# A change to a kernel

A Trainium2 kernel in Tile for eight cores. Each change is traced through the code before it is run; then its result is given, and at the end why.

## The inputs

From the reference program:

~~~python
D_MODEL = 2048
BATCH = 1
SEQ = 256
DEPTH = 1
CHUNK = 64
GLA_HEADS = 4
GLA_V = D_MODEL // 2
GLA_DV = GLA_V // GLA_HEADS
GLA_DK = GLA_DV // 2
GLA_QK = GLA_HEADS * GLA_DK
GLA_LOWRANK = 16
GLA_TAU = 16.0
CONV_WIDTH = D_MODEL // 2
CONV_K = 3
D_FF = 11 * D_MODEL // 4
EPS = 1e-6
SPLITS = (GLA_QK, GLA_QK, GLA_V, GLA_V, GLA_LOWRANK,
          CONV_WIDTH, CONV_WIDTH, CONV_WIDTH, D_MODEL, D_MODEL)
N_IN = sum(SPLITS)
kernel_name = "hybrid_gla_shortconv_convffn_adaln"
_drawn_inputs = setup_float32
def setup_float32(seed: int = 0) -> dict:
    key = jax.random.key(0)
    ks = jax.random.split(key, 16)
    nrm = lambda k, shape, scale: jax.random.normal(k, shape, jnp.float32) * scale
    return {
        "x": nrm(ks[0], (BATCH, SEQ, D_MODEL), 1.0),
        "c": nrm(ks[1], (BATCH, D_MODEL), 1.0),
        "w_ada": nrm(ks[2], (DEPTH, D_MODEL, 6 * D_MODEL), 0.5 * D_MODEL ** -0.5),
        "b_ada": nrm(ks[3], (DEPTH, 6 * D_MODEL), 0.01),
        "norm_g": 1.0 + nrm(ks[4], (DEPTH, 4, D_MODEL), 0.05),
        "w_in": nrm(ks[5], (DEPTH, D_MODEL, N_IN), D_MODEL ** -0.5),
        "w_a2": nrm(ks[6], (DEPTH, GLA_LOWRANK, GLA_QK), GLA_LOWRANK ** -0.5),
        "b_a2": nrm(ks[7], (DEPTH, GLA_QK), 0.1),
        "gla_norm_g": 1.0 + nrm(ks[8], (DEPTH, GLA_DV), 0.05),
        "w_out_gla": nrm(ks[9], (DEPTH, GLA_V, D_MODEL), GLA_V ** -0.5),
        "conv_mix_w": nrm(ks[10], (DEPTH, CONV_K, CONV_WIDTH), 0.5),
        "w_out_conv": nrm(ks[11], (DEPTH, CONV_WIDTH, D_MODEL), CONV_WIDTH ** -0.5),
        "w_o": nrm(ks[12], (DEPTH, D_MODEL, D_MODEL), D_MODEL ** -0.5),
        "w_up": nrm(ks[13], (DEPTH, D_MODEL, 2 * D_FF), D_MODEL ** -0.5),
        "ffn_conv_w": nrm(ks[14], (DEPTH, CONV_K, D_FF), 0.5),
        "w_down": nrm(ks[15], (DEPTH, D_FF, D_MODEL), D_FF ** -0.5),
    }
def setup_float32(seed=0):
    import zlib
    import numpy as np
    out = dict(_drawn_inputs(seed))
    spreads = {}
    factors = {'b_ada': 3.39, 'b_a2': 7.13, 'gla_norm_g': 7.474}
    for name, (base, spread) in spreads.items():
        noise = np.random.default_rng([zlib.crc32(name.encode()), seed]).standard_normal(out[name].shape)
        drawn = base * np.exp(spread * noise) if base else spread * noise
        out[name] = __import__('jax').numpy.asarray(drawn.astype(out[name].dtype))
    for name, factor in factors.items():
        out[name] = (out[name] * factor).astype(out[name].dtype)
    return out
def setup_inputs():
    return {k: jnp.asarray(v).astype(jnp.bfloat16) for k, v in setup_float32(0).items()}
~~~

## The kernel

This version passes the check below. Parts that the changes do not touch are left out, as marked.

~~~python
import numpy as np
import ml_dtypes
from concourse import bass, mybir
from concourse.expressions import smax
AF = mybir.ActivationFunctionType
OP = mybir.AluOpType
BF = mybir.dt.bfloat16
F32 = mybir.dt.float32
ET = mybir.EngineType
EIGHT = ("core_a", "core_b", "hbm")
G = [list(range(8))]
EPS = 1e-6
QS = 128.0 ** -0.25
def input_shard_spec():
    return {
        "w_out_gla": (None, None, EIGHT),
        "w_out_conv": (None, None, EIGHT),
        "w_o": (None, EIGHT, None),
        "w_down": (None, EIGHT, None),
        "ffn_conv_w": (None, None, EIGHT),
    }
def _consts():
    c = np.zeros((128, 393), np.float32)
    c[:, 0:128] = np.eye(128)
    s = np.arange(128)
    c[:, 128:256] = ((s[:, None] > s[None, :]) & (s[:, None] // 64 == s[None, :] // 64)) / 16.0
    c[:, 256:258] = (s[:, None] // 64 == np.arange(2)[None, :]) / 16.0
    c[:, 258:393] = 8 * (s[:, None] % 16) == np.arange(135)[None, :] - 7
    return c.astype(ml_dtypes.bfloat16)
def kernel(tc, ins, outs):
    nc = tc.nc
    out = outs[0]
    V, A, P, T, SP = nc.vector, nc.scalar, nc.gpsimd, nc.tensor, nc.sync
# ... lines 34 to 40 left out
    pid = SP.partition_id()
# ... lines 42 to 47 left out
    DEP = mybir.DependencyInfo(mybir.DependencyClass.Sync, mybir.DependencyReason.DATA)
    loads = []
    def load(o, i, depth=4, after=None):
        d = SP.dma_start(out=o, in_=i)
        if len(loads) >= depth:
            tc.add_manual_dep(d.ins, loads[-depth].ins.name, DEP, reason="in flight")
        if after is not None:
            tc.add_manual_dep(d.ins, after.ins.name, DEP, reason="yield to an exchange")
        loads.append(d)
        return d
    wada = ins["w_ada"][0].rearrange("(t p) n -> p t n", p=128)
# ... lines 59 to 65 left out
    H = (0, 1)
# ... lines 67 to 72 left out
    ):
        cst = sb.tile([128, 393], BF, name="cst")
        btt = sb.tile([128, 128], F32, name="btt")
        Q = sb.tile([16, 128], BF, name="Q")
        P6 = sb.tile([17, 704], BF, name="P6")
        msk = sb.tile([128, 2], F32, name="msk")
        wa2 = sb.tile([17, 128], BF, name="wa2")
        ones = sb.tile([128, 128], BF, name="ones")
        epsT = sb.tile([128, 1], F32, name="epsT")
# ... lines 82 to 85 left out
        A.dma_start(out=Q[:], in_=ins["c"][0].rearrange("(r p) -> r p", p=128))
        A.dma_start(out=cst[:], in_=cst_d[:])
        A.preload_act_table_set("natural_log_exp_and_others")
        bada = ins["b_ada"][0].rearrange("(j n) -> j n", j=6)
        P.dma_start(out=P6[3:9, 0:256], in_=bada[:, bass.ds(pp * 256, 256)])
        P.dma_start(out=P6[13:17, 0:256], in_=ins["norm_g"][0][:, bass.ds(pp * 256, 256)])
        P.dma_start(out=P6[9:12, 0:256], in_=ins["conv_mix_w"][0][:, bass.ds(tp_ * 256, 256)])
        P.dma_start(out=P6[12:13, 0:256], in_=ins["gla_norm_g"][:, :])
        P.dma_start(out=P6[0:3, :], in_=ins["ffn_conv_w"][0])
        P.dma_start(out=msk[:], in_=msk_d[bass.ds(pp, 1)].rearrange("a p m -> (a p) m"))
        P.dma_start(out=wa2[0:16, :], in_=ins["w_a2"][0][:, bass.ds(jp * 128, 128)])
        P.dma_start(out=wa2[16:17, :], in_=ins["b_a2"][:, bass.ds(jp * 128, 128)])
        P.dma_start(out=btt[:], in_=btt_d[:])
        xt = [sb.tile([128, 2048], BF, name=f"xt{h}", tag=f"xt{h}") for h in H]
        ada1 = sb.tile([128, 16, 2, 256], BF, name="ada1", tag="ada")
        wlr = sb.tile([128, 16, 16], BF, name="wlr")
        wza = sb.tile([128, 16, 2, 256], BF, name="wza", tag="za")
        wzb = sb.tile([128, 16, 2, 256], BF, name="wzb", tag="zb")
        wzc = sb.tile([128, 16, 256], BF, name="wzc", tag="zc")
        wz2, wz3, wz1, wga, wgb = wza[:, :, 0], wza[:, :, 1], wzb[:, :, 0], wzb[:, :, 1], wzc
        wout = sb.tile([128, 2, 8, 256], BF, name="wout", tag="wout")
        wob = sb.tile([128, 2, 2048], BF, name="wob", tag="wob")
        xsb = sb.tile([128, 2, 256], BF, name="xsb")
# ... lines 109 to 114 left out
        def winload(t, off, after=None):
            for k in range(0, 16, 4):
                load(t[:, k : k + 4, :], win[:, k : k + 4, bass.ds(off, 256)])
        qt = trp.tile([128, 16], BF, name="qt", tag="tr")
        T.transpose(qt[:], Q[:], ident[0:16, 0:16])
        cT = sb.tile([128, 16], F32, name="cT")
        ec = sb.tile([128, 16], F32, name="ec")
        sc = sb.tile([128, 16, 1], BF, name="sc")
        dg = sb.tile([128, 2, 3, 128], BF, name="dg")
        def silu_c():
            V.tensor_copy(cT[:], qt[:])
            A.activation(ec[:], cT[:], AF.Exp, scale=-1.0)
            V.tensor_scalar(ec[:], ec[:], 1.0, None, OP.add)
            V.reciprocal(ec[:], ec[:])
            V.tensor_tensor(sc[:, :, 0], cT[:], ec[:], OP.mult)
        pT = sb.tile([128, 6, 17], F32, name="pT")
        gm = sb.tile([128, 2], F32, name="gm")
        cw = sb.tile([128, 2, 3], F32, name="cw")
        def params():
            pt = acc.tile([128, 6, 18], BF, name="pt", tag="acc")
            for b in range(6):
                w = 128 if b < 5 else 64
                T.transpose(pt[0:w, b, 0:17], P6[:, 128 * b : 128 * b + w], ident[0:17, 0:17])
            V.tensor_copy(pT[:, 0:5, :], pt[:, 0:5, 0:17])
            V.tensor_copy(pT[0:64, 5, :], pt[0:64, 5, 0:17])
            V.tensor_scalar(gm[:], pT[:, 0:2, 12], msk[:, 0:1], None, OP.mult)
            V.tensor_scalar(cw[:], pT[:, 0:2, 9:12], msk[:, 1:2], None, OP.mult)
        mg1 = sb.tile([128, 8, 4], F32, name="mg1")
        mg2 = sb.tile([128, 256], F32, name="mg2")
        mgb = sb.tile([128, 8, 4], F32, name="mgb")
        mg3 = sb.tile([128, 256], F32, name="mg3")
        og_all = [sb.tile([128, 8, 2, 128], BF, name=f"oga{h}", tag=f"oga{h}") for h in H]
        ypt = [sb.tile([128, 2048], BF, name=f"ypt{h}") for h in H]
        yr = [sb.tile([128, 2048], BF, name=f"yr{h}", tag=f"yr{h}") for h in H]
        h2g = [sb.tile([128, 8, 2, 128], BF, name=f"h2g{h}") for h in H]
        ypt2 = ypt
        def ag(c, sem, dst, src, pat="R p f -> S p R f", **kw):
            inc = c.remote_dma_broadcast_einops(dst, src, remote_sem=sem, repeat=pat, **kw)
            c.wait_inc(sem, inc, acquire=[dst])
        def a2a(c, sem, dst, src):
            inc = c.remote_dma_broadcast_einops(dst, src, remote_sem=sem, rearrange="R (S t) f -> S (R t) f")
            c.wait_inc(sem, inc, acquire=[dst])
        def warm(n):
            wj = gsp.tile([128, 128], F32, name="wj", tag="gs")
            for _ in range(n):
                T.matmul(wj[:], ident, ident, start=True, stop=True)
        def fold(src, name):
            yp = acc.tile([128, 256], F32, name=f"yp{name}", tag="acc")
            for b in range(8):
                T.matmul(yp[:], cst[:, 265 - b : 393 - b], src[:, 256 * b : 256 * b + 256], start=b == 0, stop=b == 7)
            return yp
        hT = sb.tile([128, 16, 256], BF, name="hT", tag="hT")
        def xstat(h):
            junk = sb.tile([128, 2, 1024], BF, name="junk", tag=("st", "junkb")[h])
            rx = sb.tile([128, 2], F32, name="rx", tag=f"rx{h}")
            r = sb.tile([128, 1], F32, name="rsx", tag=f"rsx{h}")
            A.activation(junk[:, 0, :], xt[h][:, 0:1024], AF.Square, accum_out=rx[:, 0:1])
            V.scalar_tensor_tensor(junk[:, 1, :], xt[h][:, 1024:2048], 1.0, xt[h][:, 1024:2048], OP.mult, OP.mult, accum_out=rx[:, 1:2])
            V.tensor_tensor(r[:], rx[:, 0:1], rx[:, 1:2], OP.add)
            A.activation(r[:], r[:], AF.Ln, scale=1.0 / 2048, bias=epsT[:])
            A.activation(r[:], r[:], AF.Exp, scale=-0.5)
            return r
        def xscale(h, r):
            V.tensor_scalar(xt[h][:], xt[h][:], r[:], None, OP.mult)
        def xpose(h, q):
            tp = acc.tile([128, 4, 128], F32, name="tp", tag="acc")
            for b in range(4):
                c = 512 * q + 128 * b
                T.matmul(tp[:, b, :], xt[h][:, c : c + 128], ident, start=True, stop=True)
            eng = A.copy if q % 2 else V.tensor_copy
            eng(hT[:, 4 * q : 4 * q + 4, 128 * h : 128 * h + 128], tp[:])
# ... lines 186 to 190 left out
        mp = [[(gsp, trp)[j].tile([128, 1], F32, name="mp1", tag=("gs", "tr")[j]) for m in range(2)] for j in range(2)]
        def mv1(g):
            for k in range(4 * g, 4 * g + 4):
                for j in range(2):
                    for m in range(2):
                        mm = T.matmul(mp[j][m][:], ada1[:, k, j, 128 * m : 128 * m + 128], sc[:, k], start=k == 0, stop=k == 15)
            return mm
# ... lines 198 to 210 left out
        ) as cc:
            sems = list(cc.sems)
            def matvec(dst, wt):
                for m in range(2):
                    for k in range(16):
                        T.matmul(dst[:, m : m + 1], wt[:, k, 128 * m : 128 * m + 128], sc[:, k], start=k == 0, stop=k == 15)
            mo1 = sb.tile([128, 2, 2], F32, name="mo1")
            bc1 = sb.tile([128, 2], F32, name="bc1")
# ... lines 219 to 230 left out
        ) as cc:
# ... lines 232 to 248 left out
            ada2 = sb.tile([128, 16, 2, 256], BF, name="ada2", tag="ada")
            ada2b = sb.tile([128, 16, 256], BF, name="ada2b", tag="adab")
# ... lines 251 to 256 left out
            for k in range(16):
# ... lines 258 to 260 left out
                else:
                    (P if k in (4, 10) else V).tensor_scalar(hT[:, k, :], hT[:, k, :], a_s, b_s, OP.mult, OP.add)
            def proj(dst, wt, c0):
                for k in range(16):
                    T.matmul(dst, wt[:, k, c0 : c0 + 128], hT[:, k, :], start=k == 0, stop=k == 15)
            def proj2(wt, name):
                zp = acc.tile([128, 2, 256], F32, name=name, tag="acc")
                for m in range(2):
                    proj(zp[:, m, :], wt, 128 * m)
                return zp
            z1 = sb.tile([128, 2, 256], BF, name="z1")
            z2 = sb.tile([128, 2, 256], BF, name="z2")
            ece = sb.tile([128, 4], F32, name="ece")
            kd = sb.tile([128, 2, 128], BF, name="kd")
            vt = sb.tile([128, 2, 2, 128], BF, name="vt")
            st = sb.tile([128, 4, 256], F32, name="st", tag="st")
            stb = sb.tile([128, 4, 256], BF, name="stb")
            u = sb.tile([128, 2, 258], BF, name="u")
            V.memset(u[:, :, 0:2], 0.0)
            sr = sb.tile([128, 2, 256], BF, name="sr")
            cv = sb.tile([128, 2, 256], F32, name="cv")
            sg = sb.tile([128, 2, 2, 256], F32, name="sg")
            lrT = sb.tile([17, 256], BF, name="lrT")
# ... lines 284 to 287 left out
            S = {}
            def sigmoid(t):
                A.activation(t, t, AF.Ln, bias=1.0)
                A.activation(t, t, AF.Exp, scale=-1.0)
            er = sb.tile([128, 2, 256], F32, name="er")
            lrs = sb.tile([128, 2, 16], BF, name="lrs")
            la1 = sb.tile([128, 2, 128], F32, name="la1")
            la = sb.tile([128, 2, 128], BF, name="la")
            zn = sb.tile([128, 2, 128], F32, name="zn")
            dec = sb.tile([128, 2, 128], BF, name="dec")
            sq = sb.tile([128, 2, 256], BF, name="sq")
            og = sb.tile([128, 2, 256], F32, name="og")
            ro = sb.tile([128, 1, 256], F32, name="ro")
            ogb = sb.tile([128, 2, 256], BF, name="ogb")
            hcs = [slice(0, 128), slice(128, 256)]
            def projs(dst, wt, c0, steps={}, cols=slice(0, 256)):
                for k in range(16):
                    T.matmul(dst, wt[:, k, c0 : c0 + 128], hT[:, k, cols], start=k == 0, stop=k == 15)
                    for f in steps.get(k, ()):
                        f()
            z1p = acc.tile([128, 2, 256], F32, name="z1p", tag="acc")
            ktp = trp.tile([128, 2, 128], F32, name="ktp", tag="tr")
            projs(z1p[:, 1, :], wz1, 128)
            A.activation(z1[:, 1, :], z1p[:, 1, :], AF.Copy, scale=QS)
            for h in H:
                lrp = gsp.tile([128, 16], F32, name="lrp", tag="gs")
# ... lines 314 to 316 left out
            def s_lp():
                lp = gsp.tile([16, 2, 128], F32, name="lp", tag="gs")
                for h in H:
                    T.matmul(lp[:, h, :], lrs[:, h, :], ident, start=True, stop=True)
                V.tensor_copy(lrT[0:16, :], lp[:].rearrange("p h t -> p (h t)"))
            def s_zz():
                zz = gsp.tile([128, 2, 128], F32, name="zz", tag="gs")
                for h in H:
                    T.matmul(zz[:, h, :], lrT[:, 128 * h : 128 * h + 128], wa2[:], start=True, stop=True)
                V.tensor_scalar(zn[:], zz[:], 0.0, None, OP.min)
                V.scalar_tensor_tensor(la1[:], zn[:], 2.0, zz[:], OP.mult, OP.subtract)
                A.activation(la1[:], la1[:], AF.Exp)
                A.activation(la1[:], la1[:], AF.Ln, bias=1.0)
                V.tensor_tensor(la[:], zn[:], la1[:], OP.subtract)
            def s_ktp():
                for h in H:
                    T.matmul(ktp[:, h, :], z1[:, 1, 128 * h : 128 * h + 128], ident, start=True, stop=True)
            def s_sf():
                sf = gsp.tile([128, 260], F32, name="sf", tag="gs")
                T.matmul(sf[:, 0:256], cst[:, 128:256], la[:].rearrange("p h d -> p (h d)"), start=True, stop=True)
                for h in H:
                    T.matmul(sf[:, 256 + 2 * h : 258 + 2 * h], la[:, h, :], cst[:, 256:258], start=True, stop=True)
                A.activation(dec[:], sf[:, 0:256].rearrange("p (h d) -> p h d", h=2), AF.Exp)
                A.activation(ece[:], sf[:, 256:260], AF.Exp)
                V.tensor_tensor(kd[:], ktp[:], dec[:], OP.mult)
            projs(z1p[:, 0, :], wz1, 0, {5: [s_lp], 11: [s_zz], 13: [s_ktp]})
            A.activation(z1[:, 0, :], z1p[:, 0, :], AF.Copy, scale=QS)
            z2p = acc.tile([128, 2, 256], F32, name="z2p", tag="acc")
            projs(z2p[:, 0, :], wz2, 0)
            A.copy(z2[:, 0, :], z2p[:, 0, :])
            projs(z2p[:, 1, :], wz2, 128, {3: [s_sf]})
            A.copy(z2[:, 1, :], z2p[:, 1, :])
            vtp = trp.tile([128, 2, 2, 128], F32, name="vtp", tag="tr")
            def s_vt():
                for h in H:
                    for m in range(2):
                        T.matmul(vtp[:, h, m, :], z2[:, m, 128 * h : 128 * h + 128], ident, start=True, stop=True)
                V.tensor_copy(vt[:, 0], vtp[:, 0])
                A.copy(vt[:, 1], vtp[:, 1])
            def s_state(q):
                h, c = q // 2, q % 2
                p = slice(64 * c, 64 * c + 64)
                sp_ = gsp.tile([128, 256], F32, name="sp_", tag="gs")
                T.matmul(sp_[:], kd[p, h, :], vt[p, h].rearrange("p m d -> p (m d)"), start=True, stop=True)
                if q == 0:
                    V.tensor_copy(st[:, q, :], sp_[:])
                else:
                    V.scalar_tensor_tensor(st[:, q, :], st[:, q - 1, :], ece[:, q : q + 1], sp_[:], OP.mult, OP.add)
                A.copy(stb[:, q, :], st[:, q, :])
            z3p = acc.tile([128, 2, 256], F32, name="z3p", tag="acc")
            op = acc.tile([128, 2, 256], F32, name="op", tag="acc")
            def s_op(q):
                for m in range(2):
                    T.matmul(op[:, m, 64 * q : 64 * q + 64], stb[:, q, 128 * m : 128 * m + 128], z1[:, 0, 64 * q : 64 * q + 64], start=True, stop=True)
            projs(z3p[:, 0, :], wz3, 0, {5: [s_vt], 13: [lambda: s_state(0), lambda: s_state(1)]})
            def s_er(m):
                A.activation(er[:, m, :], z3p[:, m, :], AF.Exp, scale=-1.0)
                sigmoid(er[:, m, :])
            def s_sr(m):
                V.scalar_tensor_tensor(sr[:, m, :], z3p[:, m, :], gm[:, m : m + 1], er[:, m, :], OP.mult, OP.mult)
            projs(z3p[:, 1, :], wz3, 128, {3: [lambda: s_state(2)], 6: [lambda: s_state(3), lambda: s_er(0)], 9: [lambda: s_op(0), lambda: s_op(1)]})
            s_er(1)
            s_sr(0)
            V.tensor_tensor(u[:, :, 2:258], z2[:], z3p[:], OP.mult)
            s_sr(1)
            def s_conv():
                cvp = trp.tile([128, 2, 256], F32, name="cvp", tag="tr")
                for m in range(2):
                    for d in range(3):
                        T.matmul(cvp[:, m, :], dg[:, m, d, :], u[:, m, d : d + 256], start=d == 0, stop=d == 2)
                V.scalar_tensor_tensor(cv[:], cvp[:], 1.0 / QS, z1[:], OP.mult, OP.mult)
            def s_sq():
                A.activation(sq[:], op[:], AF.Square)
                V.tensor_tensor(og[:], op[:], sr[:], OP.mult)
            def s_ss():
                ssp = gsp.tile([128, 256], F32, name="ssp", tag="gs")
                for m in range(2):
                    T.matmul(ssp[:], ones[:], sq[:, m, :], start=m == 0, stop=m == 1)
                A.activation(ro[:, 0, :], ssp[:], AF.Ln, scale=1.0 / 256, bias=epsT[:])
                A.activation(ro[:], ro[:], AF.Exp, scale=-0.5)
                for h in H:
                    hc = hcs[h]
                    V.tensor_tensor(og[:, :, hc], og[:, :, hc], ro[:, :, hc].to_broadcast([128, 2, 128]), OP.mult)
                    V.tensor_tensor(ogb[:, :, hc], og[:, :, hc], cv[:, :, hc], OP.add)
                    ag(cc, sems[1 + h], og_all[h][:], ogb[:, :, hc], "R p b t -> S p R b t")
            gpa = acc.tile([128, 2, 256], F32, name="gpa", tag="acc")
            gpb = acc.tile([128, 2, 256], F32, name="gpb", tag="acc")
            projs(gpa[:, 0, :], wga, 0, {0: [lambda: s_op(2), lambda: s_op(3), s_sq], 9: [s_conv], 12: [s_ss]})
            projs(gpa[:, 1, :], wga, 128)
            A.activation(sg[:, 0], gpa[:], AF.Exp, scale=-1.0)
            sigmoid(sg[:, 0])
            def gate_b(h):
                A.activation(sg[:, 1, :, hcs[h]], gpb[:, :, hcs[h]], AF.Exp, scale=-1.0)
                sigmoid(sg[:, 1, :, hcs[h]])
            for m in range(2):
                projs(gpb[:, m, 0:128], wgb, 128 * m, cols=hcs[0])
            gate_b(0)
            projs(gpb[:, 0, 128:256], wgb, 0, cols=hcs[1])
            mT = [sb.tile([128, 2, 128], BF, name=f"mT{h}") for h in H]
            def mixa(h):
                hc = hcs[h]
                for i in range(2):
                    yab = acc.tile([128, 2, 128], F32, name="yab", tag="acc")
                    for m in range(2):
                        for k in range(8):
                            T.matmul(yab[:, m, :], wout[:, i, k, 128 * m : 128 * m + 128], og_all[h][:, 4 * i + k // 2, k % 2, :], start=k == 0, stop=k == 7)
                    V.tensor_tensor(sg[:, i, :, hc], sg[:, i, :, hc], yab[:], OP.mult)
                V.tensor_tensor(mT[h][:], sg[:, 0, :, hc], sg[:, 1, :, hc], OP.add)
            def mixb(h, hooks={}):
                for n in range(4):
                    wp = acc.tile([128, 512], F32, name="wp", tag="acc")
                    for k in range(2):
                        T.matmul(wp[:], mT[h][:, k, :], wob[:, k, 512 * n : 512 * n + 512], start=k == 0, stop=k == 1)
                    if n % 2:
                        V.tensor_copy(ypt[h][:, 512 * n : 512 * n + 512], wp[:])
                    else:
                        A.copy(ypt[h][:, 512 * n : 512 * n + 512], wp[:])
                    if n in hooks:
                        hooks[n]()
                a2a(cc, sems[4 + h], yr[h][:], ypt[h][:])
            x1 = [sb.tile([128, 256], F32, name=f"x1{h}") for h in H]
            def mida(h):
                yp = fold(yr[h], f"y{h}")
                junk = sb.tile([128, 256], BF, name="junk2", tag="junk2")
                ss = sb.tile([128, 1], F32, name=f"ssy{h}")
                A.activation(junk[:], yp[:], AF.Square, accum_out=ss[:])
                S["m", h] = ss, yp
            def rs2(ss, name):
                r = sb.tile([128, 1], F32, name=f"r{name}")
                sp = gsp.tile([128, 1], F32, name=f"sp{name}", tag="gs")
                T.matmul(sp[:], btt[:], ss[:], start=True, stop=True)
                A.activation(r[:], sp[:], AF.Ln, scale=1.0 / 2048, bias=epsT[:])
                A.activation(r[:], r[:], AF.Exp, scale=-0.5)
                return r
            def midq(h):
                S["r", h] = rs2(S["m", h][0], f"y{h}")
            def midr(h):
                V.scalar_tensor_tensor(x1[h][:], S["m", h][1][:], S["r", h][:], mg2[:], OP.mult, OP.mult)
                V.tensor_tensor(x1[h][:], x1[h][:], xsb[:, h, :], OP.add)
            def mids(h):
                junk = sb.tile([128, 256], BF, name="junk2", tag="junk2")
                ss = sb.tile([128, 1], F32, name=f"ssx{h}")
                A.activation(junk[:], x1[h][:], AF.Square, accum_out=ss[:])
                S["x", h] = ss
            def midt(h):
                S["r2", h] = rs2(S["x", h], f"x{h}")
            def midc(h):
                h2 = sb.tile([128, 256], BF, name=f"h2{h}")
                V.tensor_scalar(h2[:], x1[h][:], S["r2", h][:], None, OP.mult)
                tp = trp.tile([128, 2, 128], F32, name="h2p", tag="tr")
                for m in range(2):
                    T.matmul(tp[:, m, :], h2[:, 128 * m : 128 * m + 128], ident, start=True, stop=True)
                h2t = sb.tile([128, 2, 128], BF, name=f"h2t{h}")
                V.tensor_copy(h2t[:].rearrange("p m (b t) -> p m b t", b=8), tp[:].rearrange("p m (t b) -> p m b t", b=8))
                S["h2t", h] = h2t
            def rows(src, n, name):
                hi = sb.tile([128, n, 16], BF, name=f"hi{name}")
                lo = sb.tile([128, n, 16], BF, name=f"lo{name}")
                bc = src.to_broadcast([128, n, 16])
                V.tensor_copy(hi[:], bc)
                V.tensor_tensor(lo[:], bc, hi[:], OP.subtract)
                def go():
                    rp = gsp.tile([16, n, 128], F32, name=f"rp{name}", tag="gs")
                    for i in range(n):
                        T.matmul(rp[:, i, :], hi[:, i, :], ident, start=True, stop=False)
                        T.matmul(rp[:, i, :], lo[:, i, :], ident, start=False, stop=True)
                    mo = sb.tile([16, n, 128], F32, name=f"mo{name}")
                    V.tensor_copy(mo[:], rp[:])
                    return mo
                return go
            wu0 = sb.tile([128, 16, 2, 256], BF, name="wu0", tag="za")
            wug = sb.tile([128, 16, 448], BF, name="wug", tag="zb")
            wuu = sb.tile([128, 16, 448], BF, name="wuu", tag="zc")
            for g in range(2):
                for k in range(0, 16, 4):
                    load(wu0[:, k : k + 4, g, :], wup[:, k : k + 4, bass.ds(pid * 704 + 5632 * g, 256)], depth=3)
            for g, t in enumerate((wug, wuu)):
                for k in range(0, 16, 2):
                    load(t[:, k : k + 2, :], wup[:, k : k + 2, bass.ds(pid * 704 + 5632 * g + 256, 448)], depth=3 + g)
            mpa = gsp.tile([128, 2], F32, name="mpa", tag="gs")
            m2a = sb.tile([128, 2, 1], F32, name="m2a")
            mixa(0)
            projs(gpb[:, 1, 128:256], wgb, 128, cols=hcs[1])
            gate_b(1)
            mixb(0)
            mixa(1)
            matvec(mpa, ad2[0])
            V.tensor_tensor(m2a[:, :, 0], mpa[:], pT[:, 0:2, 5], OP.add)
            V.tensor_tensor(m2a[:, :, 0], m2a[:, :, 0], pT[:, 0:2, 14], OP.mult)
            ra = rows(m2a[:], 2, "a")
            mixb(1)
            moa = ra()
            ag(cc, sems[3], mg2[:], moa[:].rearrange("t n f -> t (n f)"), "R t f -> S (t R) f")
            mida(0)
            midq(0)
            mpb = gsp.tile([128, 2, 2], F32, name="mpb", tag="gs")
            matvec(mpb[:, 0], ad2[1])
            midr(0)
            mids(0)
            matvec(mpb[:, 1], ad2[2])
            m2b = sb.tile([128, 2, 2], F32, name="m2b")
            V.tensor_tensor(m2b[:, 0, :], mpb[:, 0, :], pT[:, 0:2, 6], OP.add)
            V.scalar_tensor_tensor(m2b[:, 1, :], pT[:, 0:2, 7], 1.0, mpb[:, 1, :], OP.add, OP.add)
            V.tensor_tensor(m2b[:, 1, :], m2b[:, 1, :], pT[:, 0:2, 15], OP.mult)
            ag(cc, sems[6], mgb[:], m2b[:].rearrange("p j m -> p (j m)"))
            midt(0)
            mida(1)
            def wdload(n, t, c):
                load(t[:, 0:5, c : c + 512], wdn[0:640, 512 * n : 512 * n + 512].rearrange("(t p) n -> p t n", p=128), depth=4)
                load(t[0:64, 5, c : c + 512], wdn[640:704, 512 * n : 512 * n + 512], depth=4)
            ada3 = sb.tile([128, 16, 256], BF, name="ada3", tag="wout")
            for k in range(0, 16, 4):
                load(ada3[:, k : k + 4, :], wada[:, k : k + 4, bass.ds(pid * 256 + 5 * 2048, 256)], depth=4)
            wda = sb.tile([128, 6, 1024], BF, name="wda", tag="ada")
            wdc = sb.tile([128, 6, 512], BF, name="wdc", tag="adab")
            wdd = sb.tile([128, 6, 512], BF, name="wdd", tag="wob")
            wdload(0, wda, 0)
            wdload(1, wda, 512)
            wdload(2, wdc, 0)
            wdload(3, wdd, 0)
            wd = [wda[:, :, 0:512], wda[:, :, 512:1024], wdc[:], wdd[:]]
            midc(0)
            ag(cc, sems[7], h2g[0][:], S["h2t", 0][:], "R p m f -> S p R m f")
            midq(1)
            midr(1)
            mids(1)
            midt(1)
            midc(1)
            ag(cc, sems[8], h2g[1][:], S["h2t", 1][:], "R p m f -> S p R m f")
            gs = sb.tile([128, 6, 258], BF, name="gs")
            V.memset(gs[:, :, 0:2], 0.0)
            aT = [sb.tile([128, 6, 128], BF, name=f"aT{h}") for h in H]
            fw = pT
            h2mt = sb.tile([128, 16, 256], BF, name="h2m", tag="hT")
            h2m = [h2mt[:, :, 128 * h : 128 * h + 128] for h in H]
            def modulate(h):
                for k in range(16):
                    src = h2g[h][:, :, k % 2, 16 * (k // 2) : 16 * (k // 2) + 16]
                    a_s, b_s = mgb[:, k // 2, 2 + k % 2 : 3 + k % 2], mgb[:, k // 2, k % 2 : k % 2 + 1]
                    dst = h2m[h][:, k, :].rearrange("p (r t) -> p r t", r=8)
                    if k % 4 == 1:
                        A.activation(dst, src, AF.Identity, scale=a_s, bias=b_s)
                    else:
                        (P if k in (4, 10) else V).tensor_scalar(dst, src, a_s, b_s, OP.mult, OP.add)
            def up(dst, wt, col, h):
                for k in range(16):
                    T.matmul(dst, wt[:, k, col : col + 128], h2m[h][:, k, :], start=k == 0, stop=k == 15)
            def upf(f, h):
                gu = acc.tile([128, 2, 128], F32, name="gu", tag="acc")
                w = 128
                if f < 2:
                    up(gu[:, 0, :], wu0[:, :, 0], 128 * f, h)
                    up(gu[:, 1, :], wu0[:, :, 1], 128 * f, h)
                    ug = gu[:, 1, :]
                elif f < 5:
                    up(gu[:, 0, :], wug, 128 * f - 256, h)
                    up(gu[:, 1, :], wuu, 128 * f - 256, h)
                    ug = gu[:, 1, :]
                else:
                    w = 64
                    up(gu[:, 0, :], wt[:].rearrange("p k g f -> p k (g f)"), 0, h)
                    ug = gu[64:128, 0, :]
                A.copy(gs[0:w, f, 2 + 128 * h : 130 + 128 * h], gu[0:w, 0, :])
                cf = sb.tile([128, 128], F32, name="cf", tag="cf", bufs=3)
                A.activation(cf[0:w], gu[0:w, 0, :], AF.Copy, scale=fw[0:w, f, 2:3])
                o = 128 * h
                V.scalar_tensor_tensor(cf[0:w], gs[0:w, f, o + 1 : o + 129], fw[0:w, f, 1:2], cf[0:w], OP.mult, OP.add)
                V.scalar_tensor_tensor(cf[0:w], gs[0:w, f, o : o + 128], fw[0:w, f, 0:1], cf[0:w], OP.mult, OP.add)
                A.activation(cf[0:w], cf[0:w], AF.Gelu_apprx_tanh)
                V.tensor_tensor(aT[h][0:w, f, :], cf[0:w], ug, OP.mult)
            def down(n, h, hooks={}):
                wp = acc.tile([128, 512], F32, name="wp2", tag="acc")
                for k in range(6):
                    T.matmul(wp[:], aT[h][:, k, :], wd[n][:, k, :], start=k == 0, stop=k == 5)
                    if k in hooks:
                        hooks[k]()
                if n % 2:
                    V.tensor_copy(ypt2[h][:, 512 * n : 512 * n + 512], wp[:])
                else:
                    A.copy(ypt2[h][:, 512 * n : 512 * n + 512], wp[:])
            def fina(h):
                yp = fold(yr2[h], f"z{h}")
                S["z", h] = yp
                junk = sb.tile([128, 256], BF, name="junk2", tag="junk2")
                ss = sb.tile([128, 1], F32, name=f"ssz{h}")
                A.activation(junk[:], yp[:], AF.Square, accum_out=ss[:])
                t2 = sb.tile([128, 256], F32, name=f"t2{h}", tag=f"t1{h}")
                V.tensor_tensor(t2[:], yp[:], mg3[:], OP.mult)
                S["fin", h] = ss, t2
            def finb(h):
                ss, t2 = S["fin", h]
                r = sb.tile([128, 1], F32, name=f"rz{h}")
                sp = gsp.tile([128, 1], F32, name=f"spz{h}", tag="gs")
                T.matmul(sp[:], btt[:], ss[:], start=True, stop=True)
                A.activation(r[:], sp[:], AF.Ln, scale=1.0 / 2048, bias=epsT[:])
                A.activation(r[:], r[:], AF.Exp, scale=-0.5)
                of = sb.tile([128, 256], BF, name=f"of{h}")
                V.scalar_tensor_tensor(of[:], t2[:], r[:], x1[h][:], OP.mult, OP.add)
                S["of", h] = of
            def finc(h):
                ag(cc, sems[3 + h], ofg[h][:], S["of", h][:], "R (t b) f -> S (R t) (b f)", sizes={"b": 8})
                for q in range(2):
                    SP.dma_start(out=out[0, 128 * h : 128 * h + 128, 1024 * q : 1024 * q + 1024], in_=ofg[h][:, 1024 * q : 1024 * q + 1024])
            modulate(0)
            upf(0, 0)
            upf(1, 0)
            modulate(1)
            wt = sb.tile([128, 16, 2, 64], BF, name="wt")
            P.tensor_copy(wt[:, :, 0, :], wug[:, :, 384:448])
            P.tensor_copy(wt[:, :, 1, :], wuu[:, :, 384:448])
            for h in H:
                P.memset(aT[h][64:128, 5, :], 0.0)
            for t in (wda, wdc, wdd):
                P.memset(t[64:128, 5, :], 0.0)
            upf(0, 1)
            upf(1, 1)
            for f in range(2, 6):
                upf(f, 0)
        ofg = [sb.tile([128, 2048], BF, name=f"ofg{h}", tag=f"oga{h}") for h in H]
        yr2 = [sb.tile([128, 2048], BF, name=f"yrb{h}", tag=f"xt{h}") for h in H]
        with tc.collective(
            replica_groups=G,
            shared_outs=[mg3[:], yr2[0][:], yr2[1][:], ofg[0][:], ofg[1][:]],
            sems=5,
        ) as cc:
            sems = list(cc.sems)
            mpc = gsp.tile([128, 2], F32, name="mpc", tag="gs")
            matvec(mpc, ada3)
            m3 = sb.tile([128, 2, 1], F32, name="m3")
            V.tensor_tensor(m3[:, :, 0], mpc[:], pT[:, 0:2, 8], OP.add)
            V.tensor_tensor(m3[:, :, 0], m3[:, :, 0], pT[:, 0:2, 16], OP.mult)
            rc = rows(m3[:], 2, "c")
            upf(2, 1)
            upf(3, 1)
            moc = rc()
            ag(cc, sems[0], mg3[:], moc[:].rearrange("t n f -> t (n f)"), "R t f -> S (t R) f")
            for f in range(4, 6):
                upf(f, 1)
            A.preload_act_table_set("natural_log_exp_and_others")
            for n in range(4):
                down(n, 0)
            a2a(cc, sems[1], yr2[0][:], ypt2[0][:])
            down(0, 1)
            down(1, 1)
            fina(0)
            down(2, 1, {2: lambda: finb(0)})
            finc(0)
            for c in range(2):
                wp = acc.tile([128, 256], F32, name="wp3", tag="acc")
                for k in range(6):
                    T.matmul(wp[:], aT[1][:, k, :], wd[3][:, k, 256 * c : 256 * c + 256], start=k == 0, stop=k == 5)
                (V.tensor_copy if c else A.copy)(ypt2[1][:, 1536 + 256 * c : 1792 + 256 * c], wp[:])
            a2a(cc, sems[2], yr2[1][:], ypt2[1][:])
            warm(24)
            fina(1)
            finb(1)
            finc(1)
~~~

## The check

Each version is built for the chip and then run in the instruction-level simulator with its race detector on. The run must end, and the outputs must be finite and agree with the reference within bounds. A version can fail by a data race, a semaphore race, a deadlock, NaN or inf, wrong values, a read of memory that it has not written, or a refusal by the build. The simulator fills memory that was never written with NaN and refuses most reads of bytes that still belong to an earlier tile. Tile gives a tile its slot at its first write; tiles of one tag take their slots in the order in which the code first writes them, while other ready work may be reordered; a deadlock over slots is found when the kernel is built.

## Change 1, to the kernel above

~~~diff
--- before.py
+++ after.py
@@ -341,11 +341,11 @@
                 V.tensor_tensor(kd[:], ktp[:], dec[:], OP.mult)
             projs(z1p[:, 0, :], wz1, 0, {5: [s_lp], 11: [s_zz], 13: [s_ktp]})
             A.activation(z1[:, 0, :], z1p[:, 0, :], AF.Copy, scale=QS)
-            z2p = acc.tile([128, 2, 256], F32, name="z2p", tag="acc")
-            projs(z2p[:, 0, :], wz2, 0)
-            A.copy(z2[:, 0, :], z2p[:, 0, :])
-            projs(z2p[:, 1, :], wz2, 128, {3: [s_sf]})
-            A.copy(z2[:, 1, :], z2p[:, 1, :])
+            z2p = [acc.tile([128, 256], F32, name=f"z2p{m}", tag="acc") for m in range(2)]
+            projs(z2p[0][:], wz2, 0, {13: [s_sf]})
+            A.copy(z2[:, 0, :], z2p[0][:])
+            projs(z2p[1][:], wz2, 128)
+            A.copy(z2[:, 1, :], z2p[1][:])
             vtp = trp.tile([128, 2, 2, 128], F32, name="vtp", tag="tr")
             def s_vt():
                 for h in H:
@@ -363,21 +363,21 @@
                 else:
                     V.scalar_tensor_tensor(st[:, q, :], st[:, q - 1, :], ece[:, q : q + 1], sp_[:], OP.mult, OP.add)
                 A.copy(stb[:, q, :], st[:, q, :])
-            z3p = acc.tile([128, 2, 256], F32, name="z3p", tag="acc")
+            z3p = [acc.tile([128, 256], F32, name=f"z3p{m}", tag="acc") for m in range(2)]
             op = acc.tile([128, 2, 256], F32, name="op", tag="acc")
             def s_op(q):
                 for m in range(2):
                     T.matmul(op[:, m, 64 * q : 64 * q + 64], stb[:, q, 128 * m : 128 * m + 128], z1[:, 0, 64 * q : 64 * q + 64], start=True, stop=True)
-            projs(z3p[:, 0, :], wz3, 0, {5: [s_vt], 13: [lambda: s_state(0), lambda: s_state(1)]})
+            projs(z3p[0][:], wz3, 0, {4: [s_vt], 10: [lambda: s_state(0), lambda: s_state(1)], 15: [lambda: s_state(2)]})
             def s_er(m):
-                A.activation(er[:, m, :], z3p[:, m, :], AF.Exp, scale=-1.0)
+                A.activation(er[:, m, :], z3p[m][:], AF.Exp, scale=-1.0)
                 sigmoid(er[:, m, :])
             def s_sr(m):
-                V.scalar_tensor_tensor(sr[:, m, :], z3p[:, m, :], gm[:, m : m + 1], er[:, m, :], OP.mult, OP.mult)
-            projs(z3p[:, 1, :], wz3, 128, {3: [lambda: s_state(2)], 6: [lambda: s_state(3), lambda: s_er(0)], 9: [lambda: s_op(0), lambda: s_op(1)]})
+                V.tensor_tensor(u[:, m, 2:258], z2[:, m, :], z3p[m][:], OP.mult)
+                V.scalar_tensor_tensor(sr[:, m, :], z3p[m][:], gm[:, m : m + 1], er[:, m, :], OP.mult, OP.mult)
+            projs(z3p[1][:], wz3, 128, {3: [lambda: s_state(3)], 5: [lambda: s_er(0), lambda: s_op(0), lambda: s_op(1)], 12: [lambda: s_op(2), lambda: s_op(3)]})
+            s_sr(0)
             s_er(1)
-            s_sr(0)
-            V.tensor_tensor(u[:, :, 2:258], z2[:], z3p[:], OP.mult)
             s_sr(1)
             def s_conv():
                 cvp = trp.tile([128, 2, 256], F32, name="cvp", tag="tr")
@@ -400,18 +400,19 @@
                     V.tensor_tensor(ogb[:, :, hc], og[:, :, hc], cv[:, :, hc], OP.add)
                     ag(cc, sems[1 + h], og_all[h][:], ogb[:, :, hc], "R p b t -> S p R b t")
             gpa = acc.tile([128, 2, 256], F32, name="gpa", tag="acc")
-            gpb = acc.tile([128, 2, 256], F32, name="gpb", tag="acc")
-            projs(gpa[:, 0, :], wga, 0, {0: [lambda: s_op(2), lambda: s_op(3), s_sq], 9: [s_conv], 12: [s_ss]})
+            gpb = acc.tile([128, 2, 128], F32, name="gpb", tag="acc")
+            projs(gpa[:, 0, :], wga, 0, {0: [s_sq], 7: [s_conv], 8: [s_ss]})
             projs(gpa[:, 1, :], wga, 128)
             A.activation(sg[:, 0], gpa[:], AF.Exp, scale=-1.0)
             sigmoid(sg[:, 0])
-            def gate_b(h):
-                A.activation(sg[:, 1, :, hcs[h]], gpb[:, :, hcs[h]], AF.Exp, scale=-1.0)
+            def gate_b(h, gp):
+                A.activation(sg[:, 1, :, hcs[h]], gp, AF.Exp, scale=-1.0)
                 sigmoid(sg[:, 1, :, hcs[h]])
             for m in range(2):
                 projs(gpb[:, m, 0:128], wgb, 128 * m, cols=hcs[0])
-            gate_b(0)
-            projs(gpb[:, 0, 128:256], wgb, 0, cols=hcs[1])
+            gate_b(0, gpb[:, :, 0:128])
+            gpb1 = trp.tile([128, 2, 128], F32, name="gpb1", tag="tr")
+            projs(gpb1[:, 0, :], wgb, 0, cols=hcs[1])
             mT = [sb.tile([128, 2, 128], BF, name=f"mT{h}") for h in H]
             def mixa(h):
                 hc = hcs[h]
@@ -496,22 +497,19 @@
             mpa = gsp.tile([128, 2], F32, name="mpa", tag="gs")
             m2a = sb.tile([128, 2, 1], F32, name="m2a")
             mixa(0)
-            projs(gpb[:, 1, 128:256], wgb, 128, cols=hcs[1])
-            gate_b(1)
-            mixb(0)
-            mixa(1)
             matvec(mpa, ad2[0])
+            projs(gpb1[:, 1, :], wgb, 128, cols=hcs[1])
+            gate_b(1, gpb1[:])
             V.tensor_tensor(m2a[:, :, 0], mpa[:], pT[:, 0:2, 5], OP.add)
             V.tensor_tensor(m2a[:, :, 0], m2a[:, :, 0], pT[:, 0:2, 14], OP.mult)
             ra = rows(m2a[:], 2, "a")
-            mixb(1)
+            mixb(0)
             moa = ra()
             ag(cc, sems[3], mg2[:], moa[:].rearrange("t n f -> t (n f)"), "R t f -> S (t R) f")
-            mida(0)
-            midq(0)
+            mixa(1)
             mpb = gsp.tile([128, 2, 2], F32, name="mpb", tag="gs")
             matvec(mpb[:, 0], ad2[1])
-            midr(0)
+            mixb(1, {0: lambda: mida(0), 2: lambda: midq(0), 3: lambda: midr(0)})
             mids(0)
             matvec(mpb[:, 1], ad2[2])
             m2b = sb.tile([128, 2, 2], F32, name="m2b")
@@ -520,32 +518,30 @@
             V.tensor_tensor(m2b[:, 1, :], m2b[:, 1, :], pT[:, 0:2, 15], OP.mult)
             ag(cc, sems[6], mgb[:], m2b[:].rearrange("p j m -> p (j m)"))
             midt(0)
+            midc(0)
+            ag(cc, sems[7], h2g[0][:], S["h2t", 0][:], "R p m f -> S p R m f")
             mida(1)
+            midq(1)
+            midr(1)
+            mids(1)
+            midt(1)
             def wdload(n, t, c):
                 load(t[:, 0:5, c : c + 512], wdn[0:640, 512 * n : 512 * n + 512].rearrange("(t p) n -> p t n", p=128), depth=4)
                 load(t[0:64, 5, c : c + 512], wdn[640:704, 512 * n : 512 * n + 512], depth=4)
             ada3 = sb.tile([128, 16, 256], BF, name="ada3", tag="wout")
-            for k in range(0, 16, 4):
-                load(ada3[:, k : k + 4, :], wada[:, k : k + 4, bass.ds(pid * 256 + 5 * 2048, 256)], depth=4)
             wda = sb.tile([128, 6, 1024], BF, name="wda", tag="ada")
             wdc = sb.tile([128, 6, 512], BF, name="wdc", tag="adab")
             wdd = sb.tile([128, 6, 512], BF, name="wdd", tag="wob")
             wdload(0, wda, 0)
             wdload(1, wda, 512)
+            for k in range(0, 16, 4):
+                load(ada3[:, k : k + 4, :], wada[:, k : k + 4, bass.ds(pid * 256 + 5 * 2048, 256)], depth=4)
             wdload(2, wdc, 0)
             wdload(3, wdd, 0)
             wd = [wda[:, :, 0:512], wda[:, :, 512:1024], wdc[:], wdd[:]]
-            midc(0)
-            ag(cc, sems[7], h2g[0][:], S["h2t", 0][:], "R p m f -> S p R m f")
-            midq(1)
-            midr(1)
-            mids(1)
-            midt(1)
-            midc(1)
-            ag(cc, sems[8], h2g[1][:], S["h2t", 1][:], "R p m f -> S p R m f")
             gs = sb.tile([128, 6, 258], BF, name="gs")
             V.memset(gs[:, :, 0:2], 0.0)
-            aT = [sb.tile([128, 6, 128], BF, name=f"aT{h}") for h in H]
+            aT = sb.tile([128, 6, 256], BF, name="aT")
             fw = pT
             h2mt = sb.tile([128, 16, 256], BF, name="h2m", tag="hT")
             h2m = [h2mt[:, :, 128 * h : 128 * h + 128] for h in H]
@@ -563,39 +559,33 @@
                     T.matmul(dst, wt[:, k, col : col + 128], h2m[h][:, k, :], start=k == 0, stop=k == 15)
             def upf(f, h):
                 gu = acc.tile([128, 2, 128], F32, name="gu", tag="acc")
-                w = 128
-                if f < 2:
-                    up(gu[:, 0, :], wu0[:, :, 0], 128 * f, h)
-                    up(gu[:, 1, :], wu0[:, :, 1], 128 * f, h)
-                    ug = gu[:, 1, :]
-                elif f < 5:
-                    up(gu[:, 0, :], wug, 128 * f - 256, h)
-                    up(gu[:, 1, :], wuu, 128 * f - 256, h)
-                    ug = gu[:, 1, :]
-                else:
-                    w = 64
-                    up(gu[:, 0, :], wt[:].rearrange("p k g f -> p k (g f)"), 0, h)
-                    ug = gu[64:128, 0, :]
-                A.copy(gs[0:w, f, 2 + 128 * h : 130 + 128 * h], gu[0:w, 0, :])
-                cf = sb.tile([128, 128], F32, name="cf", tag="cf", bufs=3)
-                A.activation(cf[0:w], gu[0:w, 0, :], AF.Copy, scale=fw[0:w, f, 2:3])
                 o = 128 * h
-                V.scalar_tensor_tensor(cf[0:w], gs[0:w, f, o + 1 : o + 129], fw[0:w, f, 1:2], cf[0:w], OP.mult, OP.add)
-                V.scalar_tensor_tensor(cf[0:w], gs[0:w, f, o : o + 128], fw[0:w, f, 0:1], cf[0:w], OP.mult, OP.add)
+                up(gu[:, 0, :], wu0[:, :, 0], 128 * f, h)
+                up(gu[:, 1, :], wu0[:, :, 1], 128 * f, h)
+                A.copy(gs[:, f, 2 + o : 130 + o], gu[:, 0, :])
+                cf = sb.tile([128, 128], F32, name="cf", tag="cf", bufs=2)
+                A.activation(cf[:], gu[:, 0, :], AF.Copy, scale=fw[:, f, 2:3])
+                V.scalar_tensor_tensor(cf[:], gs[:, f, o + 1 : o + 129], fw[:, f, 1:2], cf[:], OP.mult, OP.add)
+                V.scalar_tensor_tensor(cf[:], gs[:, f, o : o + 128], fw[:, f, 0:1], cf[:], OP.mult, OP.add)
+                A.activation(cf[:], cf[:], AF.Gelu_apprx_tanh)
+                V.tensor_tensor(aT[:, f, o : o + 128], cf[:], gu[:, 1, :], OP.mult)
+            cfw = [sb.tile([128, 256], F32, name=f"cfw{f}") for f in range(4)]
+            def gatef(f, gp, w=128):
+                cf = cfw[f - 2]
+                A.copy(gs[0:w, f, 2:258], gp)
+                A.activation(cf[0:w], gp, AF.Copy, scale=fw[0:w, f, 2:3])
+                V.scalar_tensor_tensor(cf[0:w], gs[0:w, f, 1:257], fw[0:w, f, 1:2], cf[0:w], OP.mult, OP.add)
+                V.scalar_tensor_tensor(cf[0:w], gs[0:w, f, 0:256], fw[0:w, f, 0:1], cf[0:w], OP.mult, OP.add)
                 A.activation(cf[0:w], cf[0:w], AF.Gelu_apprx_tanh)
-                V.tensor_tensor(aT[h][0:w, f, :], cf[0:w], ug, OP.mult)
-            def down(n, h, hooks={}):
+            def down(n, h, c0=0, c1=512):
                 wp = acc.tile([128, 512], F32, name="wp2", tag="acc")
                 for k in range(6):
-                    T.matmul(wp[:], aT[h][:, k, :], wd[n][:, k, :], start=k == 0, stop=k == 5)
-                    if k in hooks:
-                        hooks[k]()
+                    T.matmul(wp[:], aT[:, k, 128 * h : 128 * h + 128], wd[n][:, k, :], start=k == 0, stop=k == 5)
                 if n % 2:
                     V.tensor_copy(ypt2[h][:, 512 * n : 512 * n + 512], wp[:])
                 else:
                     A.copy(ypt2[h][:, 512 * n : 512 * n + 512], wp[:])
-            def fina(h):
-                yp = fold(yr2[h], f"z{h}")
+            def fina(h, yp):
                 S["z", h] = yp
                 junk = sb.tile([128, 256], BF, name="junk2", tag="junk2")
                 ss = sb.tile([128, 1], F32, name=f"ssz{h}")
@@ -613,61 +603,87 @@
                 of = sb.tile([128, 256], BF, name=f"of{h}")
                 V.scalar_tensor_tensor(of[:], t2[:], r[:], x1[h][:], OP.mult, OP.add)
                 S["of", h] = of
-            def finc(h):
-                ag(cc, sems[3 + h], ofg[h][:], S["of", h][:], "R (t b) f -> S (R t) (b f)", sizes={"b": 8})
-                for q in range(2):
-                    SP.dma_start(out=out[0, 128 * h : 128 * h + 128, 1024 * q : 1024 * q + 1024], in_=ofg[h][:, 1024 * q : 1024 * q + 1024])
+            def finc(h, sem):
+                n = len(sem)
+                for q in range(n):
+                    p = slice(128 // n * q, 128 // n * (q + 1))
+                    ag(cc, sem[q], ofg[h][p, :], S["of", h][p, :], "R (t b) f -> S (R t) (b f)", sizes={"b": 8})
+                for q in range(n):
+                    p = slice(128 // n * q, 128 // n * (q + 1))
+                    dst = out[0, 128 * h : 128 * h + 128, :].rearrange("(r s t) n -> s r t n", r=8, s=n)[q]
+                    for c in range(3 - n):
+                        cs = slice(1024 * c, 1024 * c + 1024) if n == 1 else slice(0, 2048)
+                        SP.dma_start(out=dst[:, :, cs], in_=ofg[h][p, cs])
             modulate(0)
+            midc(1)
+            ag(cc, sems[8], h2g[1][:], S["h2t", 1][:], "R p m f -> S p R m f")
+            A.preload_act_table_set("gelu_apprx_tanh_and_others")
             upf(0, 0)
             upf(1, 0)
             modulate(1)
+            upf(0, 1)
+            upf(1, 1)
             wt = sb.tile([128, 16, 2, 64], BF, name="wt")
-            P.tensor_copy(wt[:, :, 0, :], wug[:, :, 384:448])
-            P.tensor_copy(wt[:, :, 1, :], wuu[:, :, 384:448])
-            for h in H:
-                P.memset(aT[h][64:128, 5, :], 0.0)
+            for k in range(0, 16, 4):
+                P.tensor_copy(wt[:, k : k + 4, 0, :], wug[:, k : k + 4, 384:448])
+            P.memset(aT[64:128, 5, :], 0.0)
             for t in (wda, wdc, wdd):
                 P.memset(t[64:128, 5, :], 0.0)
-            upf(0, 1)
-            upf(1, 1)
-            for f in range(2, 6):
-                upf(f, 0)
+            gt = [trp.tile([128, 256], F32, name="gt", tag="tr") for f in range(2)]
+            gt.append(gsp.tile([128, 256], F32, name="gt2", tag="gs"))
+            for k in range(16):
+                for f in range(3):
+                    T.matmul(gt[f][:], wug[:, k, 128 * f : 128 * f + 128], h2mt[:, k, :], start=k == 0, stop=k == 15)
+            for f in range(3):
+                gatef(f + 2, gt[f][:])
+            ut = [acc.tile([128, 256], F32, name="ut", tag="acc") for f in range(4)]
+            def tail(k):
+                T.matmul(ut[3][:], wt[:, k].rearrange("p g f -> p (g f)"), h2mt[:, k, :], start=k == 0, stop=k == 15)
+            for k in range(16):
+                if k % 2 == 0:
+                    P.tensor_copy(wt[:, k : k + 2, 1, :], wuu[:, k : k + 2, 384:448])
+                for f in range(3):
+                    T.matmul(ut[f][:], wuu[:, k, 128 * f : 128 * f + 128], h2mt[:, k, :], start=k == 0, stop=k == 15)
+                if k >= 2:
+                    tail(k - 2)
+            tail(14)
+            tail(15)
+            for f in range(3):
+                V.tensor_tensor(aT[:, f + 2, :], cfw[f][:], ut[f][:], OP.mult)
+            gatef(5, ut[3][0:64, :], 64)
+            V.tensor_tensor(aT[0:64, 5, :], cfw[3][0:64, :], ut[3][64:128, :], OP.mult)
         ofg = [sb.tile([128, 2048], BF, name=f"ofg{h}", tag=f"oga{h}") for h in H]
         yr2 = [sb.tile([128, 2048], BF, name=f"yrb{h}", tag=f"xt{h}") for h in H]
         with tc.collective(
             replica_groups=G,
             shared_outs=[mg3[:], yr2[0][:], yr2[1][:], ofg[0][:], ofg[1][:]],
-            sems=5,
+            sems=7,
         ) as cc:
             sems = list(cc.sems)
+            A.preload_act_table_set("natural_log_exp_and_others")
+            for n in range(2):
+                for h in H:
+                    down(n, h)
             mpc = gsp.tile([128, 2], F32, name="mpc", tag="gs")
             matvec(mpc, ada3)
             m3 = sb.tile([128, 2, 1], F32, name="m3")
             V.tensor_tensor(m3[:, :, 0], mpc[:], pT[:, 0:2, 8], OP.add)
             V.tensor_tensor(m3[:, :, 0], m3[:, :, 0], pT[:, 0:2, 16], OP.mult)
             rc = rows(m3[:], 2, "c")
-            upf(2, 1)
-            upf(3, 1)
+            down(2, 0)
             moc = rc()
             ag(cc, sems[0], mg3[:], moc[:].rearrange("t n f -> t (n f)"), "R t f -> S (t R) f")
-            for f in range(4, 6):
-                upf(f, 1)
-            A.preload_act_table_set("natural_log_exp_and_others")
-            for n in range(4):
-                down(n, 0)
+            down(3, 0)
             a2a(cc, sems[1], yr2[0][:], ypt2[0][:])
-            down(0, 1)
-            down(1, 1)
-            fina(0)
-            down(2, 1, {2: lambda: finb(0)})
-            finc(0)
-            for c in range(2):
-                wp = acc.tile([128, 256], F32, name="wp3", tag="acc")
-                for k in range(6):
-                    T.matmul(wp[:], aT[1][:, k, :], wd[3][:, k, 256 * c : 256 * c + 256], start=k == 0, stop=k == 5)
-                (V.tensor_copy if c else A.copy)(ypt2[1][:, 1536 + 256 * c : 1792 + 256 * c], wp[:])
-            a2a(cc, sems[2], yr2[1][:], ypt2[1][:])
-            warm(24)
-            fina(1)
+            down(2, 1)
+            a2a(cc, sems[2], yr2[1][:, 0:1536], ypt2[1][:, 0:1536])
+            down(3, 1)
+            a2a(cc, sems[3], yr2[1][:, 1536:2048], ypt2[1][:, 1536:2048])
+            warm(4)
+            fina(0, fold(yr2[0], "z0"))
+            warm(4)
+            finb(0)
+            finc(0, sems[4:5])
+            fina(1, fold(yr2[1], "z1"))
             finb(1)
-            finc(1)
+            finc(1, sems[5:7])
~~~

### Trace

1. The diff, in order.
 - z2p becomes two "acc" tiles; s_sf moves to k=13 of the first projection.
 - z3p becomes two "acc" tiles; s_vt, s_state, s_op and s_er hooks move; `u` is written per m inside s_sr.
 - gpb shrinks to [128,2,128]; the second half of the tokens goes to gpb1 ("tr"); s_conv and s_ss sit at k=7 and 8.
 - matvec(mpa) goes ahead of gpb1's second half; the mg2 exchange goes ahead of mixa(1); mida/midq/midr(0) become hooks of mixb(1).
 - midc(0) and sems[7] come earlier; ada3 loads move after wda; midc(1) and sems[8] go behind modulate(0).
 - aT becomes one [128,6,256] tile; new cfw, gatef, gt, ut, tail; cf has 2 buffers.
 - finc takes a list of semaphores; the last collective has 7; yr2[1] arrives in two column pieces.

2. z2p and s_sf. `la` comes from s_zz at k=11 of the z1p[:,0] pass, ktp from k=13 of it. s_sf is now at k=13 of the next pass, after both. sf writes columns 0:256, then 256:260, in one bank with start=True; by the Trainium skill on PSUM, start clears bits and not data, and each group is a single matmul, so nothing is lost. `ece` and `kd` precede s_state(0). Closed.

3. z3p hooks. s_vt at k=4 follows both A.copy writes of z2. s_state(0), (1) are at k=10, (2) at k=15 of z3p[0], (3) at k=3 of z3p[1]; st[:, q-1] is always written earlier. s_op(0), (1) at k=5 read stb 0 and 1; s_op(2), (3) at k=12 read stb 2 and 3. s_sq at k=0 of gpa then finds all 256 columns of op. s_er(0) reads z3p[0], complete and in its own bank. Closed.

4. `u`: s_sr(0) and s_sr(1) write u[:, m, 2:258], each with one SBUF and one PSUM input; columns 0:2 come from the memset. s_conv at k=7 of gpa follows both. s_ss at k=8 reads sq, og and cv, all written in earlier lines. Closed.

5. "acc" order by first write: z1p, z2p0, z2p1, z3p0, z3p1, op, gpa, gpb, yab. With four slots z3p1 follows z1p, op follows z2p0, gpa follows z2p1, and gpb follows z3p0, whose last read is s_sr(0), earlier in the code. Is four right? The pool lines are left out. `mp` holds two "gs" and two "tr" tiles at once, so of 8 banks at most 4 remain for acc; that it is exactly 4 is not shown.

6. "tr" order: ktp, vtp, cvp, gpb1, h2p(0), h2p(1), gt0, gt1. gpb1 takes vtp's slot after the vt copies; h2p(1) takes gpb1's after gate_b(1). gpb1[:,0] ends its group before gpb1[:,1] starts, so no open group is cleared. Closed.

7. "gs" order: mpa, rpa, mpb, spy0, spx0, spy1, spx1, gt2. mpb stays live through mixb(1) while spy0 uses the other slot. spx0 needs a slot that spy0 or mpb has left: the last read of spy0, in midq(0), and the V reads into m2b all precede midt(0). With two slots nothing waits on a later line.

8. mixb(1) hooks: n=0 wp, then yp by fold; n=1, n=2 two more wp; n=3 wp takes the first wp's slot, whose copy is done. yp frees at midr(0), run at n=3; mida(1)'s yp follows it. fold reads yr[0], whose a2a closes mixb(0), and midr reads mg2, whose ag is before mixa(1). Every core sends both before waiting here, so no cross-core cycle arises.

9. wuu loads take tag "zc", still read by the later projs(gpb1[:,1], wgb). Can that read depend on a load behind wuu? It depends on hT and wgb, and on PE order behind matvec(mpa, ad2[0]). ada2's tile is made far above; its load lines are left out, but nothing printed puts them behind wuu. ada3 ("wout") waits for mixa(1), wda and wdc for the mpb matvecs, wdd for mixb(1): all earlier lines. The depth-4 dependency points backwards. Closed for the printed part.

10. midc(1) behind modulate(0): modulate(0) needs h2g[0] and mgb, both sent before. S["h2t", 1] is set by midc(1) before ag sems[8], and modulate(1) follows that wait. Still within the second collective. Closed.

11. upf and gatef. gs has zeros at 0:2; upf(f,0) writes 2:130 and upf(f,1) reads 128:256 and 129:257 after writing 130:258. gatef writes 2:258 at once and reads 1:257 and 0:256. Tokens in h2mt run 0..255. Same tap columns of fw. Closed.

12. gt and ut. At k=0 three groups start in three banks, so no start clears another. ut[0..2] start at k=0, ut[3] at k=2 through tail(0). wt[0:2,1] is copied at k=0, wt[14:16,1] at k=14; tail(14) and tail(15) follow. Gate halves are copied for all k before. Four live ut tiles follow four gu tiles; with four acc slots each gets one. With three, ut[3] would wait on ut[0], read only after the tail, and hang; the deciding line is left out.

13. The tail's product: ut[3] rows 0:64 are gate, 64:128 up. The V product reads cfw[3] in SBUF at 0 and ut[3] in PSUM at 64: one PSUM input, and not two SBUF inputs, so the quadrant warning on the VectorE page is not met. aT[64:128,5] and the wd tiles there are memset to zero, so down's k=5 reads no unwritten bytes.

14. Space: cfw adds 4096 bytes, cf drops 512, aT stays 3072. The printed tiles sum to about 206752 bytes of about 212,800, some 6 KiB free, and the growth is 3584.

15. Last collective: sems 0, 1, 2, 3, 4, 5 and 6 are used once each, 7 asked. ypt2[1][:, 0:1536] is complete after down(2,1), the rest after down(3,1). fold(yr2[1]) follows both waits. mg3 is acquired before fina. wj slots in "gs" need no reader.

16. finc(1): source rows are 8t+b. Half q holds t=8q..8q+7; the exchange puts rank R at partition 64q+8R+t'. The output view "(r s t)" with r=8, s=2, t=8 gives row 16r+8q+t', the same token. For n=1 two column halves cover 2048, for n=2 one full piece. Closed for values.

17. Is a [8,8,2048] destination against a [64,2048] source accepted? Element counts agree, 131072 each, and the SBUF side steps partitions in dim 0 only. The DMA skill page measures a DRAM-to-DRAM copy "with the two sides' dims split differently", so hardware takes such a pair; whether the builder demands equal shapes is not shown.

18. The set name gelu_apprx_tanh_and_others fits the Trainium skill's naming of a separate gelu_apprx_tanh set; Copy and Identity are filler in every set. The full name is not printed there.

19. Forecast: no certain fault was found. The riskiest new access is the four ut tiles together, closed by the bank count if acc has four slots; next comes the unequal DMA shape, where the element counts are equal but the builder's demand is not shown. A pass is expected.

Verdict before the run: it passes the check (chance of passing: 77 in 100).

### Result

The version passed the check.

## Why change 1 passed

A near version read memory that it had not written, or went out of bounds:

~~~text
concourse.bass_interp.WorkerFailure: Worker process crashed during simulation: 1 (exit code 1), 2 (exit code 1), 3 (exit code 1), 4 (exit code 1), 5 (exit code 1), 6 (exit code 1), 7 (exit code 1), 8 (exit code 1)
Worker 1 raised RuntimeError: Attempt to read data for sbuf tensor cv_429 (id: 63) accessed memory that's uninitialized
(The other workers' errors are in this exception's `raised`, and on stderr.)
~~~

From that version to this one:

~~~diff
--- before.py
+++ after.py
@@ -402,5 +402,5 @@
             gpa = acc.tile([128, 2, 256], F32, name="gpa", tag="acc")
             gpb = acc.tile([128, 2, 128], F32, name="gpb", tag="acc")
-            projs(gpa[:, 0, :], wga, 0, {0: [s_sq], 5: [s_ss], 9: [s_conv]})
+            projs(gpa[:, 0, :], wga, 0, {0: [s_sq], 7: [s_conv], 8: [s_ss]})
             projs(gpa[:, 1, :], wga, 128)
             A.activation(sg[:, 0], gpa[:], AF.Exp, scale=-1.0)
~~~

The place most easily broken is the hook order in `projs(gpa[:, 0, :], wga, 0, {0: [s_sq], 7: [s_conv], 8: [s_ss]})`. `projs` calls each hook after the matmul of its `k`, so the dictionary fixes the traced order. `s_conv` writes all of `cv` with `V.scalar_tensor_tensor(cv[:], cvp[:], 1.0 / QS, z1[:], ...)`. `s_ss` reads it in `V.tensor_tensor(ogb[:, :, hc], og[:, :, hc], cv[:, :, hc], OP.add)`. At 7 and 8 the write is traced first, so Tile has a read-after-write to order.

The near version had `5: [s_ss], 9: [s_conv]`. The add was traced before the only write of `cv`, so no dependency on that write could hold it back. Its message names this: `sbuf tensor cv_429` "accessed memory that's uninitialized". The kernel before the change kept the order with `9: [s_conv], 12: [s_ss]`.

The inputs of both hooks are also earlier: `s_sr(0)` and `s_sr(1)` fill `u[:, m, 2:258]`, and `s_sq` at 0 fills `sq` and `og`.

The deciding rule comes from the code and the message: a reader must be traced after the writer of its bytes. Tile supplies the wait but does not reverse the traced order.

The trace in hindsight. The forecast was right. Step 4 decided it: it placed `s_conv` at 7 before `s_ss` at 8 and named `cv` among the reads.

Step 17 is false in "so hardware takes such a pair": the words it quotes describe copies on the DMA page that timed out with 65,536 or more descriptors per engine, not on trn2, so they support no such inference.

The other recounts agree, including about 206752 bytes with each tile rounded up to 32, growth of 3584, and seven semaphores used once each.

Steps 5 to 7 and 12 rested on left-out pool lines, and step 9 on the left-out `ad2`. The result settles that the slots suffice, the space fits, and the builder accepts the output DMA's shapes and the preload name.

To carry over. When hooks keyed by loop index are moved, list them in the order they will be called and check that each tile a hook reads, as `cv` here, has its writer earlier in the traced order.
